# A change to a kernel

A Trainium2 kernel in raw Bass. Each change is traced through the code before it is run; then its result is given, and at the end why.

## The inputs

From the reference program:

~~~python
D_MODEL = 1024
BATCH = 1
SEQ = 512
DEPTH = 1
N_HEADS = 8
HEAD_DIM = 64
N_KV_GROUPS = 2
HEADS_PER_GROUP = N_HEADS // N_KV_GROUPS
ATTN_WIDTH = N_HEADS * HEAD_DIM
KV_WIDTH = N_KV_GROUPS * HEAD_DIM
CMP_BLOCK = 32
CMP_STRIDE = 16
CMP_HIDDEN = 128
SEL_BLOCK = 64
SEL_TOP = 16
WINDOW = 512
Q_CHUNK = 64
FORCE_BONUS = 1.0e4
NEG_INF = -1.0e30
CONV_CH = 512
CONV_WIDTH = 31
FFN_DIM = 2816
FFN_CONV_WIDTH = 3
NORM_EPS = 1e-6
IN_SIZES = (ATTN_WIDTH, KV_WIDTH, KV_WIDTH, KV_WIDTH, KV_WIDTH, KV_WIDTH, KV_WIDTH,
            3 * N_HEADS, 2 * CONV_CH, 2 * D_MODEL)
N_IN = sum(IN_SIZES)
DEPTH_2 = 2
GRID_W = 64
Q_BLOCK = 128
EPS = 1e-6
ROPE_THETA = 10000.0
A_HEADS = 8
A_KV_HEADS = 2
A_GROUPS = A_HEADS // A_KV_HEADS
A_Q = A_HEADS * HEAD_DIM
A_KV = A_KV_HEADS * HEAD_DIM
A_OUT = A_Q
B_HEADS = 8
B_NOPE = 64
B_ROPE = 32
B_V = 64
B_Q_LORA = 256
B_KV_LORA = 128
B_OUT = B_HEADS * B_V
C_HEADS = 16
C_KV_HEADS = 4
C_GROUPS = C_HEADS // C_KV_HEADS
WINDOW_2 = 128
def setup_inputs(seed=0):
    out = dict(first_inputs(seed))
    for name, value in second_inputs(seed + 1).items():
        if name != "x":
            out[name + "_2"] = value
    return out
def setup_inputs(seed=0):
    import zlib
    import numpy as np
    out = dict(_drawn_inputs(seed))
    spreads = {}
    factors = {'cmp_pe_k': 8.0,
     'cmp_pe_v': 2.926,
     'conv_dw_b': 3.756,
     'conv_ln_g': 2.813,
     'conv_ln_b': 7.92,
     'ffn_dw_b': 4.115,
     'norm_w_2': 8.0,
     'ada_b_2': 4.52,
     'a_q_norm_2': 8.0,
     'a_k_norm_2': 8.0,
     'b_q_lora_norm_2': 8.0,
     'b_kv_lora_norm_2': 8.0,
     'b_w_uq_2': 3.18,
     'b_w_uk_2': 3.374,
     'c_sink_2': 8.0,
     'final_norm_2': 2.842}
    for name, (base, spread) in spreads.items():
        noise = np.random.default_rng([zlib.crc32(name.encode()), seed]).standard_normal(out[name].shape)
        drawn = base * np.exp(spread * noise) if base else spread * noise
        out[name] = __import__('jax').numpy.asarray(drawn.astype(out[name].dtype))
    for name, factor in factors.items():
        out[name] = (out[name] * factor).astype(out[name].dtype)
    return out
~~~

## The kernel

This version passes the check below. Parts that the changes do not touch are left out, as marked.

~~~python
from contextlib import ExitStack
import numpy as np
import concourse.bass as bass
from concourse import mybir
F32 = mybir.dt.float32
F32R = mybir.dt.float32r
I32 = mybir.dt.int32
ACT = mybir.ActivationFunctionType
ALU = mybir.AluOpType
AX_X = mybir.AxisListType.X
P = 128
T = 512
TT = T // P
D = 1024
DC = D // P
EPS = 1e-6
NEG = -1.0e30
HEADS = 8
HD = 64
CMP_BLOCK, CMP_STRIDE = 32, 16
NCMP = (T - CMP_BLOCK) // CMP_STRIDE + 1
NCP = 32
TAPS = 31
CONV_CH = 512
CC = CONV_CH // P
# ... lines 26 to 31 left out
UNITS = (
# ... lines 33 to 50 left out
UNIT = {u: n for n, u in enumerate(UNITS)}
NU = len(UNITS)
WS = 5
# ... lines 54 to 66 left out
PREP_K = {12: 0, 13: 1, 20: 2, 24: 3}
PREP_Q = {11: 0, 13: 1, 21: 2, 25: 3}
PREP_R = {10: 0, 19: 1}
# ... lines 70 to 76 stand in the diff
def c_heads(p):
    a = p // 4 * 8 + p % 4
    return a, a + 4
def c_slope(h):
# ... lines 81 to 90 stand in the diff
ADA_UP = 2 * FC - ADA_AT
def fa_first(i):
    return (i - 20) // 2 if 20 <= i < 36 and i % 2 == 0 else None
# ... lines 94 to 96 left out
class Signal:
    def __init__(self, sem, name, known, found):
        self.sem, self.name, self.known, self.found, self.n = sem, name, known, found, 0
    def up(self, key, by=1):
        self.n += by
        self.found[(self.name, key)] = self.n
        return self.sem, by
    def at(self, key):
        return self.sem, self.known.get((self.name, key), 1)
class Banks:
    def __init__(self, tiles, signals, known, found):
        self.tiles, self.signals, self.known, self.found = tiles, signals, known, found
        self.last, self.turn = {}, {}
    def take(self, pe, pool, key):
        n = self.turn.get(pool, 0)
        self.turn[pool] = n + 1
        b = pool[n % len(pool)]
        if b in self.last:
            name, step = self.known.get(("freed", self.last[b]), ("sq_ready", "x"))
            pe.wait_ge(*self.signals[name].at(step))
        self.last[b] = key
        self.found[("bank", key)] = b
        return self.tiles[b]
    def of(self, key):
        return self.tiles[self.known.get(("bank", key), 0)]
    def freed(self, key, signal, step):
        self.found[("freed", key)] = (signal.name, step)
LIN, SC, TR, OB = (0, 1), (2, 3), (4, 5), (6, 7)
WIDE = LIN + SC
H_BANKS = (6, 7)
UP, CACT = (0, 1, 2, 3, 6, 7), (4, 5)
Q_BANKS = (1, 2, 0, 3)
# ... lines 129 to 135 stand in the diff
    with ctx:
        def sb(name, cols, dt=F32):
            return ctx.enter_context(nc.sbuf_tensor(name, [P] + list(cols), dt))
# ... lines 139 to 142 left out
        bank = Banks([ctx.enter_context(nc.psum_tensor(f"bank{b}", [P, 512], F32)) for b in range(8)],
                     signals, known, found)
        with nc.sbuf_tensor("h_first", [P, 16 * T], F32) as h_use:
# ... lines 146 to 148 left out
        with nc.sbuf_tensor("first", [P, 16 * T], F32) as first_use:
# ... lines 150 to 157 left out
        whi = sb("whi", [WS, D], F32R)
        with nc.sbuf_tensor("raw", [P, WS, D], F32) as raw:
            pass
        wlo = sb("wlo", [WS, D], F32R)
# ... lines 162 to 164 left out
        nmax, rsum, rinv = sb("nmax", [192]), sb("rsum", [192]), sb("rinv", [192])
        XB, AB = DC * T, 18048
        xbuf = sb("xbuf", [XB])
        with nc.sbuf_tensor("arena", [P, AB], F32) as arena:
# ... lines 169 to 175 left out
        xT = xbuf[:].rearrange("p (c t) -> p c t", c=DC)
        place = [0]
        def area(n, at=None):
# ... lines 179 to 184 left out
        def col(name, i=0, n=1):
            return cols[:, COLS[name][0] + i:COLS[name][0] + i + n]
# ... lines 187 to 194 left out
        distc = area(TT * NCP)
# ... lines 196 to 202 left out
        cp = area(768).rearrange("p (s n) -> p s n", s=3)
# ... lines 204 to 226 left out
        spread2 = area(T)
# ... lines 228 to 237 left out
        eckv, ekr = area(T), area(T)
# ... lines 239 to 261 left out
        rsb = hs[:, 0, :]
        shr = sb("shr", [2, DC, 2], F32R)
        rawb = statf[:, 340:346]
# ... lines 265 to 286 left out
        landed = [signal(f"landed{r}") for r in range(WS)]
        w_hi = signal("w_hi")
        w_split = signal("w_split")
        unit_done = signal("unit_done")
        pe_did = signal("pe_did")
# ... lines 292 to 294 left out
        sq_ready = signal("sq_ready")
        act_did = signal("act_did")
# ... lines 297 to 300 left out
        dve_did = signal("dve_did")
        sm_ready = signal("sm_ready")
        pool_did = signal("pool_did")
        stored = signal("stored")
# ... lines 305 to 315 left out
        def ab_scale(p, half, qt, n=1):
# ... lines 317 to 319 left out
        def c_window(qt):
            k0 = max(qt - 1, 0)
            return k0, min(qt + 1, TT - 1) - k0 + 1
        def pt_cols(p, half, qt):
            k0, nk = c_window(qt)
# ... lines 325 to 328 left out
        def p3c(i, half, sink=0):
# ... lines 330 to 335 left out
        def _(pe):
            mm = nc.tensor.matmul
            def h_parts(k):
                return hhi[:, k, :], hlo[:, k, :]
            def y_parts(k):
                return yhi(k), ylo(k)
            def unit(name, i, src=h_parts, first=None, inline=True, pool=WIDE, extra=None):
                u = UNIT[(name, i)]
                s = u % WS
                state = {}
                def piece(k):
                    if k == 0:
                        pe.wait_ge(w_split.sem, u + 1)
                        state["b"] = bank.take(pe, pool, (name, i))
                    if first:
                        pe.wait_ge(*first(k))
                    b = state["b"]
                    hi, lo = src(k)
                    for part, (w, x) in enumerate(((whi, hi), (whi, lo), (wlo, hi))):
                        m = mm(b[:, :], w[:, s, k * P:(k + 1) * P], x,
                               start=(k == 0 and part == 0), stop=(k == DC - 1 and part == 2))
                    if extra:
                        m = extra(k, s)
                    if k == DC - 1:
                        m.then_inc(*unit_done.up(u))
                if inline:
                    for k in range(DC):
                        piece(k)
# ... lines 364 to 371 stand in the diff
                return m
            def raw_units(tag, layer, units, src, sums_, spread_):
                def first_extra(k, s):
                    if k == 4:
# ... lines 376 to 378 left out
                    return bias(tag, layer, 0, k, s)
# ... lines 380 to 392 left out
            def sums(name, c, n, src=None, ready=None, pool=TR):
                pe.wait_ge(*(ready(c) if ready else sq_ready.at((name, c))))
                if c == 0:
                    bank.take(pe, pool, (name, "sum"))
                b = bank.tiles[found[("bank", (name, "sum"))]]
# ... lines 398 to 405 left out
            def sums_part(name, b, part, at=0):
                if part == 0:
                    pe.wait_ge(*dve_did.at((name, "acc", DC - 2)))
                    src = sq_sum[name]
                else:
                    pe.wait_ge(*sq_ready.at((name, DC - 1)))
                    src = sqt[:, known.get(("sqslot", (name, DC - 1)), 0), :]
                for tt in range(TT):
                    m = mm(b[:, at + tt:at + tt + 1], src[:, tt * P:(tt + 1) * P], ones[:, 0:1],
                           start=(part == 0 and at + tt == 0), stop=(part == 1), skip_group_check=True)
                return m
            def sums_once(name, part=None, pool=TR):
                for x in (0, 1) if part is None else (part,):
                    b = bank.take(pe, pool, (name, "sum")) if x == 0 else bank.tiles[found[("bank", (name, "sum"))]]
# ... lines 420 to 432 stand in the diff
            def n_scores(s):
                i, b, qt = n_steps[s]
# ... lines 435 to 439 left out
                banks = [bank.take(pe, N_S, ("S", "N", s, half)) for half in range(2)]
# ... lines 441 to 460 left out
                b = bank.tiles[found[("bank", ("O", "N", s // TT))]]
# ... lines 462 to 477 left out
            def cmp_scores(qt):
# ... lines 479 to 486 left out
                m.then_inc(*s_done.up(("cmp", qt)))
            def cmp_turn(qt):
                pe.wait_ge(*dve_did.at(("cmp", "p", qt)))
# ... lines 490 to 492 left out
                m.then_inc(*pt_done.up(("cmp", qt)))
            def cmp_values(i):
                pe.wait_ge(*ptc.at(("cmp", TT - 1)))
# ... lines 496 to 511 left out
                b = bank.tiles[found[("bank", ("conv", i))]]
# ... lines 513 to 606 left out
            for i in range(2 * FC):
                part = unit("up", i, src=y_parts, first=(lambda k: dve_did.at(("n2lo", k))) if i == 0 else None,
                            inline=False, pool=UP)
# ... lines 610 to 624 left out
            def down_rows(i):
                pe.wait_ge(w_split.sem, UNIT[("down", i)] + 1)
                pe.wait_ge(*dve_did.at(("fa", i)))
            for part in (2, 3, 7), (6, 4, 5, 1, 0):
                for i in range(2):
# ... lines 630 to 636 left out
                    if n == 0:
                        m.then_inc(*unit_done.up(UNIT[("down", i)]))
            for i in range(2, LATE):
# ... lines 640 to 642 left out
                m.then_inc(*unit_done.up(UNIT[("down", i)]))
# ... lines 644 to 646 left out
                b = bank.tiles[found[("bank", ("fe", "sum"))]]
# ... lines 648 to 656 left out
            for n in range(DC):
                for i in range(LATE if n >= 2 else FC - 1, FC):
                    m = down_block(i, n)
                    if n == DC - 1:
                        m.then_inc(*unit_done.up(UNIT[("down", i)]))
                    elif i == FC - 1:
                        m.then_inc(*pe_did.up(("down", n)))
            def head_sums(c):
                pe.wait_ge(*sq_ready.at(("qk", c)))
                if c == 0:
                    bank.take(pe, TR, ("qk", "sum"))
                b = bank.tiles[found[("bank", ("qk", "sum"))]]
                for tt in range(TT):
                    m = mm(b[:, tt * 10 + 2 * c:tt * 10 + 2 * c + 2],
                           sqt[:, known.get(("sqslot", ("qk", c)), 0), tt * P:(tt + 1) * P], sel2[:, :],
# ... lines 672 to 678 stand in the diff
            for c in range(5):
                unit(*(("eq", c) if c < 4 else ("ek", 0)), pool=E_BANKS)
                if c == 0:
# ... lines 682 to 684 left out
            unit("ev", 0, pool=E_BANKS)
# ... lines 686 to 739 left out
                b = bank.tiles[found[("bank", ("O", "AB", p))]]
# ... lines 741 to 761 left out
            def key_prep(j):
                b = bank.take(pe, C_R, ("KN", j))
                mm(b[:, :], uk[:, j * P:(j + 1) * P], eckv[:, :], start=True, stop=True).then_inc(*pe_did.up(("KN", j)))
# ... lines 765 to 775 left out
            eout = {}
            for i in range(n + 4):
# ... lines 778 to 798 left out
                for j, k0, k1 in EOUT_FIRST.get(i, ()):
                    if k0 == 0:
                        eout[j] = unit("eout", j, src=e_parts, first=lambda k: dve_did.at(("ey", k)), inline=False,
                                       pool=EOUT_BANKS)
                    for k in range(k0, k1):
                        eout[j](k)
            for j in range(len(eout)):
                eout[j](DC - 1)
            for i in range(len(eout), DC):
                unit("eout", i, src=e_parts, pool=EOUT_REST)
# ... lines 809 to 815 stand in the diff
                unit("ov", i, pool=O_BANKS)
            turn_unit("ov", 0, otmp[:, 0, :])
            unit("og", 0, pool=C_FILL[1:])
            turn_unit("ov", 1, otmp[:, 1, :])
            def c_scores(i):
                p, qt = c_steps[i]
                k0, nk = c_window(qt)
                banks = [bank.take(pe, C_S, ("S", i, half)) for half in range(2)]
# ... lines 824 to 838 left out
            def c_values(i):
# ... lines 840 to 849 left out
                for kt in (qt - 1,) if qt < TT - 1 else (qt - 1, qt):
                    q0 = max(kt - 1, 0)
                    nq = min(kt + 1, TT - 1) - q0 + 1
                    for half in range(2):
                        g = p // 4 * 2 + half
                        m = mm(b[64 * half:64 * half + 64, q0 * P:(q0 + nq) * P], ov[:, kt, g * HD:(g + 1) * HD],
                               pt_c(p, half, kt, q0 - kt + 1, nq), start=(kt == 0), stop=(kt == TT - 1),
                               skip_group_check=True)
# ... lines 858 to 863 stand in the diff
                    c_scores(i)
                if i < n - TT:
                    part = unit("og", i // TT + 1, inline=False, pool=C_FILL) if i % TT == 0 else part
                    for k in range(3 * (i % TT), min(3 * (i % TT) + 3, DC)):
                        part(k)
                if 2 <= i < n + 2:
# ... lines 870 to 879 stand in the diff
            g.memset(ident[:, :], 0.0).then_inc(*pool_did.up("ident0"))
            g.memset(ones[:, :], 1.0).then_inc(*pool_did.up("ones"))
            g.memset(sel2[:, :], 0.0).then_inc(*pool_did.up("sel0"))
            pool.wait_ge(*pool_did.at("sel0"))
            g.memset(sel2[0:64, 0:1], 1.0).then_inc(*pool_did.up("sel1"))
            g.memset(sel2[64:128, 1:2], 1.0).then_inc(*pool_did.up("sel2"))
# ... lines 886 to 899 stand in the diff
                    split(u // WS, u % WS)
                if end // WS > turn:
                    with pool.Fori(turn, end // WS, 1) as at:
                        for s in range(WS):
                            split(at, s)
                for u in range(max(end // WS * WS, first), end):
                    split(u // WS, u % WS)
            def split_part(u, part):
                s = u % WS
                if part == 0:
                    pool.wait_ge(landed[s].sem, u // WS * 16 + 16)
# ... lines 911 to 919 stand in the diff
                p, qt = c_steps[i]
                pool.wait_ge(*dve_did.at(("C", "rinv", i)))
# ... lines 922 to 924 left out
                        .then_inc(*p_norm.up(("C", i, half)))
            def c_sink(i):
# ... lines 927 to 934 stand in the diff
            for i in range(len(c_steps)):
                c_norm(i)
                if i + 3 < len(c_steps):
                    c_sink(i + 3)
# ... lines 939 to 944 stand in the diff
            def load(turn, s, wait):
                if wait:
                    sp.wait_ge(unit_done.sem, turn * WS + (s + 1 - WS))
                u = turn * WS + s
                src = d["w"][bass.ds(u, 1)] if wait else d["w"][u:u + 1]
                sp.dma_start(raw[:, s, :], src.rearrange("a p n -> (a p) n")).then_inc(landed[s].sem, 16)
            load(0, 0, False)
            for c in range(0, DC, 2):
                sp.dma_start(xT[:, c, :], d["xT"][c]).then_inc(*xload[c].up(0, 16))
            load(0, 1, False)
            sp.dma_start(cols[:, DC:], d["cols"][:, DC:]).then_inc(*loaded.up("cols", 16))
            for s in range(2, WS):
                load(0, s, False)
            with sp.Fori(1, NU // WS, 1) as turn:
                for s in range(WS):
# ... lines 960 to 969 stand in the diff
            sqn = [0]
            def square(name, c, src, ready, scale=1.0):
# ... lines 972 to 984 left out
                A(sqt[:, s, :], src, ACT.Square, scale=scale).then_inc(*sq_ready.up((name, c)))
# ... lines 986 to 993 left out
            def raw_high(tag, c, src, gain, ready):
                act.wait_ge(*ready)
                A(src(c)[0], xT[:, c, :], ACT.Copy, scale=gain).then_inc(*act_did.up((tag, "rhi", c)))
            def rms_copy(tag):
                act.wait_ge(*pe_did.at((tag, "spread")))
                A(rsb, bank.of((tag, "spread"))[:, :], ACT.Copy).then_inc(*act_did.up((tag, "rsb")))
            def raw_add(unit_, x):
                act.wait_ge(*dve_did.at((*unit_, "scaled")))
                b = bank.of(unit_)[:, :]
                A(b, b, ACT.Identity, bias=rawb[:, x:x + 1]).then_inc(*act_did.up((*unit_, "added")))
                act.wait_ge(*act_did.at((*unit_, "added")))
            def h_high(name, first=0, n=DC, shift=None):
                for c in range(first, n):
                    act.wait_ge(*dve_did.at((name, "hs", c)))
                    if shift is None:
                        A(hhi[:, c, :], h_bank(c), ACT.Copy).then_inc(*act_did.up((name, "hhi", c)))
# ... lines 1010 to 1012 left out
            for c in range(1, DC, 2):
                act.dma_start(xT[:, c, :], d["xT"][c]).then_inc(*xload[c].up(0, 16))
# ... lines 1015 to 1017 left out
            for c in range(DC):
# ... lines 1019 to 1022 left out
                if c == 0:
                    A(bank.tiles[ACC_BANK][:, :], xT[:, c, :], ACT.Square).then_inc(*act_did.up(("n1", "sq0")))
# ... lines 1025 to 1029 left out
            act.dma_start(distc, d["distc"]).then_inc(*tables_load.up("dist", 16))
# ... lines 1031 to 1060 left out
            for i in range(4):
                if i == 2:
                    act.wait_ge(*dve_did.at("cubic"))
                    A(gel[:, 0, 256:256 + 4 * NCP], gel[:, 0, 128:128 + 4 * NCP], ACT.Tanh,
                      scale=0.7978845608028654).then_inc(*act_did.up("gelu"))
# ... lines 1066 to 1182 left out
            def ffn_conv(i):
# ... lines 1184 to 1186 left out
                A(ua[:, i % 4, :], bank.of(("up", i))[:, :], ACT.Identity,
                  scale=col("ffw", order_up(i) * 3 + 2), bias=col("ffb", order_up(i)))\
# ... lines 1189 to 1276 left out
            A(qkr[:, 8, :], ek, ACT.Copy).then_inc(*act_did.up("ekhi"))
            gate_tanh("ega", 1)
            gate_tanh("ega", 2)
            def ab_exp(s):
                p, qt = ab_steps[s]
                for half in range(2):
                    x = n_col(p, half, qt)
                    act.wait_ge(*sm_ready.at(("AB", s)))
                    A(abp[:, s % 3, half, :], abp[:, s % 3, half, :], ACT.Exp, bias=nmax[:, x:x + 1],
                      scale=ab_scale(p, half, qt), accum_out=rsum[:, x:x + 1]).then_inc(*p_ready.up(("AB", s, half)))
# ... lines 1287 to 1294 left out
            def prep_copy(name, i, dst, rows):
                act.wait_ge(*pe_did.at((name, i)))
                A(dst, bank.of((name, i))[0:rows, :], ACT.Copy).then_inc(*act_did.up((name, i)))
                bank.freed((name, i), act_did, (name, i))
            def prep_high(name, j, to):
# ... lines 1300 to 1302 left out
                A(to[j % 2][0], bank.of((name, j))[:, :], ACT.Copy).then_inc(*act_did.up((name, j)))
            n = len(ab_steps)
            for i in range(n + 7):
# ... lines 1306 to 1318 left out
                if i - 3 in PREP_R:
                    j = PREP_R[i - 3]
                    act.wait_ge(*dve_did.at(("QR", j, "rope")))
                    A(QR[j][0], QRraw[j], ACT.Copy).then_inc(*act_did.up(("QR", j, "hi")))
                if i == KEY_ROPE + 3:
                    act.wait_ge(*dve_did.at(("KR", "rope")))
                    A(KR[0], ekr[:, :], ACT.Copy).then_inc(*act_did.up(("KR", "hi")))
                if i % 2 and i < 2 * len(AB_FILL):
                    gate_tanh(*AB_FILL[i // 2])
                if i >= 8 and (i - 8) % TT == 0:
                    p = (i - 8) // TT
                    act.wait_ge(*dve_did.at(("AB", "y", p)))
                    A(yhi(p) if p < 4 else qkr[:, p - 4, :], sqt[:, p % 2, :], ACT.Copy, scale=0.5)\
                        .then_inc(*act_did.up(("AB", "yhi", p)))
# ... lines 1333 to 1338 stand in the diff
            act.dma_start(distC, d["distC"]).then_inc(*tabload.up("distC", 16))
            for i in range(DC):
                if i < len(RAW_O):
                    raw_add(RAW_O[i], 3 + i)
                evac("oq", i, yhi(i), scale=col("qsc", i))
# ... lines 1344 to 1352 left out
            def og_evac(i):
                act.wait_ge(*unit_done.at(UNIT[("og", i)]))
                if i >= 3:
                    act.wait_ge(*dve_did.at(("C", "y", i - 3)))
                A(osg[:, i % 3, :], bank.of(("og", i))[:, :], ACT.Tanh, scale=0.5).then_inc(*act_did.up(("og", i)))
            def c_exp(i):
                p, qt = c_steps[i]
                for half in range(2):
                    x = c_col(p, half, qt)
                    act.wait_ge(*sm_ready.at(("C", i, half)))
                    act.wait_ge(*pool_did.at(("C", "sink", i)))
                    A(p3c(i, half, 1), p3c(i, half, 1), ACT.Exp, bias=nmax[:, x:x + 1],
                      scale=-1.0, accum_out=rsum[:, x:x + 1]).then_inc(*p_ready.up(("C", i, half)))
            def c_copy(i):
                p, qt = c_steps[i]
                k0, nk = c_window(qt)
# ... lines 1369 to 1376 left out
            for i in range(n + 5):
# ... lines 1378 to 1383 left out
                if i >= 8 and (i - 8) % TT == 0:
                    p = (i - 8) // TT
                    act.wait_ge(*dve_did.at(("C", "y", p)))
# ... lines 1387 to 1393 stand in the diff
            def link(ins):
                ins.then_inc(*dve_did.up(("link", dve_did.n)))
                dve.wait_ge(dve_did.sem, dve_did.n)
# ... lines 1397 to 1400 left out
            def inverse_root(y, b, n, key=None):
                v, t = b[:, 128:128 + n], b[:, 192:192 + n]
                if key in ROOTS:
                    V.reciprocal(t, v).then_inc(*dve_did.up((key, "square")))
                    dve.wait_ge(*act_did.at((key, "root")))
# ... lines 1406 to 1417 left out
            def add_square(name, c):
                x = sqt[:, known.get(("sqslot", (name, c)), 0), :]
                dve.wait_ge(*sq_ready.at((name, c)))
# ... lines 1421 to 1425 left out
            def raw_low(tag, c, src, gain):
                hi, lo = src(c)
                dve.wait_ge(*act_did.at((tag, "rhi", c)))
                V.scalar_tensor_tensor(lo, xT[:, c, :], gain, hi.bitcast(F32), ALU.mult, ALU.subtract)\
                    .then_inc(*dve_did.up((tag, "rlo", c)))
            def raw_scale(tag, unit_, j, x):
                dve.wait_ge(*unit_done.at(UNIT[unit_]))
                link(V.tensor_reduce(rawb[:, x:x + 1], bank.of((tag, "bias", j))[:, 0:2], AX_X, ALU.add))
                bank.freed((tag, "bias", j), dve_did, ("link", dve_did.n - 1))
                dve.wait_ge(*act_did.at((tag, "rsb")))
                b = bank.of(unit_)[:, :]
                V.tensor_tensor(b, b, rsb, ALU.mult).then_inc(*dve_did.up((*unit_, "scaled")))
            def h_split(name, src, gain, shift=None, first=0, n=DC + 1):
                dve.wait_ge(*pe_did.at((name, "spread")))
                b = bank.of((name, "spread"))
                for c in range(first, n):
                    if c < DC:
                        if c >= 2:
                            dve.wait_ge(*dve_did.at((name, "h", c - 2)))
                        V.scalar_tensor_tensor(h_bank(c), src(c), gain(c), b[:, :], ALU.mult, ALU.mult)\
# ... lines 1446 to 1448 left out
                    if c >= 1:
                        k = c - 1
                        dve.wait_ge(*act_did.at((name, "hhi", k)))
                        if shift is None:
                            V.tensor_tensor(hlo[:, k, :], h_bank(k), hhi[:, k, :].bitcast(F32),
                                            ALU.subtract).then_inc(*dve_did.up((name, "h", k)))
# ... lines 1455 to 1458 left out
            def raw_split(tag, units, x, gain, shift):
                src = lambda c: xT[:, c, :]
# ... lines 1461 to 1476 left out
            for c in range(DC):
# ... lines 1478 to 1481 left out
                if c and c < DC - 1:
                    acc = bank.tiles[ACC_BANK][:, :]
                    dve.wait_ge(*act_did.at(("n1", "sq0")))
                    dve.wait_ge(*sq_ready.at(("n1", c)))
# ... lines 1486 to 1494 left out
            def conv_scale(i):
                dve.wait_ge(*unit_done.at(UNIT[("conv", i)]))
                dve.wait_ge(*act_did.at(("n1", "rsb")))
# ... lines 1498 to 1506 left out
            TAPS_FIRST = (1, 1, 4, 1)
            steps = [(k, c) for c in range(CC) for k in range(TAPS - 1, TAPS - 1 - TAPS_FIRST[c], -1)]
# ... lines 1509 to 1518 left out
            def taps(n):
                for k, c in steps[:n]:
                    tap(k, c)
                del steps[:n]
# ... lines 1523 to 1626 left out
            def n_max(s):
# ... lines 1628 to 1630 left out
                for half in range(2):
# ... lines 1632 to 1634 left out
                    V.tensor_tensor_reduce(np_[:, s % 3, half, 0:L], bank.of(("S", "N", s, half))[:, 0:L],
                                           dist[:, T - L:T], -n_slope(i + 4 * half), 3.0e38, ALU.add, ALU.min,
                                           nmax[:, x:x + 1]).then_inc(*sm_ready.up(("N", s, half)))
# ... lines 1638 to 1655 left out
            def n_add_cmp(i):
                dve.wait_ge(*act_did.at(("cmp", "o", i)))
                V.tensor_tensor(nacc(i), nacc(i), ncmp(i), ALU.add).then_inc(*dve_did.up(("N", "o", i)))
            def o_low(i):
                dve.wait_ge(*act_did.at(("ohi", i)))
# ... lines 1661 to 1677 stand in the diff
                r = rinv[:, x:x + 8]
                dve.wait_ge(*p_ready.at(("cmp", qt)))
                link(V.tensor_reduce(rsum[:, x:x + 8], c3, AX_X, ALU.add))
# ... lines 1681 to 1685 left out
                V.tensor_tensor(c3, c3, r.unsqueeze(2).to_broadcast([P, HEADS, NCP]), ALU.mult)\
                    .then_inc(*dve_did.up(("cmp", "p", qt)))
# ... lines 1688 to 1711 left out
            def low_z(c):
                dve.wait_ge(*act_did.at(("zhi", c)))
                V.scalar_tensor_tensor(ylo(4 + c), cacc[:, c, :], 0.5, yhi(4 + c).bitcast(F32),
                                       ALU.mult, ALU.subtract).then_inc(*dve_did.up(("y", 4 + c)))
            n = len(n_steps)
            for i in range(n + 7):
# ... lines 1718 to 1725 left out
                if i >= 7 and (i - 7) % TT == 0 and i < n + 7:
                    n_out((i - 7) // TT)
                if i + 1 in N_HIGH:
# ... lines 1729 to 1736 stand in the diff
            var_rstd()
            for c in range(CC):
                scale_z(c)
# ... lines 1740 to 1743 left out
            def merged_low(i):
                dve.wait_ge(*act_did.at(("mhi", i)))
                V.scalar_tensor_tensor(hlo[:, i, :], merged[:, i, :], 0.5, hhi[:, i, :].bitcast(F32),
                                       ALU.mult, ALU.subtract).then_inc(*dve_did.up(("m", i)))
            for i in range(DC):
                dve.wait_ge(*unit_done.at(UNIT[("y", i)]))
# ... lines 1750 to 1763 left out
            for i in range(DC):
                dve.wait_ge(*unit_done.at(UNIT[("wout", i)]))
# ... lines 1766 to 1772 left out
                V.scalar_tensor_tensor(ylo(i), xT[:, i, :], col("n2g", i), yhi(i).bitcast(F32),
                                       ALU.mult, ALU.subtract).then_inc(*dve_did.up(("n2lo", i)))
# ... lines 1775 to 1792 left out
            def fa_low(i):
                dve.wait_ge(*act_did.at(("fhi", i)))
                V.scalar_tensor_tensor(hlo[:, i % DC, :], fa[:, i, :], 0.5, hhi[:, i % DC, :].bitcast(F32),
                                       ALU.mult, ALU.subtract).then_inc(*dve_did.up(("fa", i)))
            def ffn_scale(i):
                dve.wait_ge(*unit_done.at(UNIT[("up", i)]))
# ... lines 1799 to 1801 left out
                V.tensor_tensor(b[:, :], b[:, :], spread2, ALU.mult).then_inc(*dve_did.up(("un", i)))
# ... lines 1803 to 1818 left out
            dve.wait_ge(*act_did.at("spread2"))
# ... lines 1820 to 1848 left out
            for i in range(DC):
                if i < DC - 1:
                    dve.wait_ge(*pe_did.at(("down", i)))
                else:
                    dve.wait_ge(*unit_done.at(UNIT[("down", FC - 1)]))
# ... lines 1854 to 1860 left out
            raw_low("e", DC - 1, raw_e, fgn[:, DC - 1:DC])
            def norm_in_place(name, gain, key):
# ... lines 1863 to 1869 stand in the diff
            dve.wait_ge(*pe_did.at(("fe", "sum")))
            b = bank.of(("fe", "sum"))
            v, w = b[:, 128:128 + 2 * TT], stat[:, 2, 0:TT]
            link(V.tensor_scalar(v[:, 0:TT], b[:, 0:TT], 1.0 / D, EPS, ALU.mult, ALU.add))
            link(V.tensor_scalar(w, v[:, 0:TT], EPS * D, None, ALU.mult))
            link(V.tensor_tensor(w, b[:, TT:2 * TT], w, ALU.add))
            link(V.tensor_scalar(v[:, TT:2 * TT], w, 1.0 / D, None, ALU.mult))
# ... lines 1877 to 1927 left out
            V.tensor_tensor(qkr[:, 9, :], ek, qkr[:, 8, :].bitcast(F32), ALU.subtract).then_inc(*dve_did.up("eklo"))
# ... lines 1929 to 1939 left out
                    link(V.tensor_tensor_reduce(abp[:, s % 3, half, :], bank.of(("S", "AB", s, half))[:, :], zero, 1.0,
                                                -3.0e38, ALU.add, ALU.max, nmax[:, x + half:x + half + 1]))
# ... lines 1942 to 2043 left out
            def c_max(i):
                p, qt = c_steps[i]
                k0, nk = c_window(qt)
# ... lines 2047 to 2052 left out
                    V.tensor_tensor_reduce(p3c(i, half), bank.of(("S", i, half))[:, 0:nk * P],
                                           distC[:, j0:j0 + nk * P], -c_slope(h), nsink[:, h:h + 1],
                                           ALU.add, ALU.min, nmax[:, x:x + 1])\
# ... lines 2056 to 2100 left out
def kernel(**inputs):
# ... lines 2102 to 2106 left out
        return np.concatenate(blocks, axis=1)
    w_in = a["w_in"][0]
    at = np.cumsum([0, 512, 128, 128, 128, 128, 128, 128, 24, 1024, 2048])
    col = lambda w, start, n=P: w[:, start:start + n]
    pair = lambda w, start, h0, h1: cat(col(w, start + h0 * HD, HD), col(w, start + h1 * HD, HD))
    up, down = a["ffn_w_up"][0], a["ffn_w_down"][0]
# ... lines 2113 to 2179 left out
    end = np.arange(NCP)[None, None, :] * CMP_STRIDE + CMP_BLOCK - 1
    distc = np.where((t >= end) & (np.arange(NCP) < NCMP)[None, None, :], end - t, NEG)\
# ... lines 2182 to 2188 left out
    half = np.arange(P)[:, None] % 32
# ... lines 2190 to 2218 left out
~~~

## The check

Each version is built for the chip and then run in the instruction-level simulator with its race detector on. The run must end, and the outputs must be finite and agree with the reference within bounds. A version can fail by a data race, a semaphore race, a deadlock, NaN or inf, wrong values, a read of memory that it has not written, or a refusal by the build. The simulator fills memory that was never written with NaN and refuses most reads of bytes that still belong to an earlier tile. The race detector takes semaphore waits and drains, with what follows from them, as order. Queue order serves between TensorE's matmuls and transposes, except in the row-tile case below; on another engine it does not order a compute instruction's write after an earlier compute instruction's read, whatever the distance. It also counts as data races, when nothing orders them, two engines on one PSUM bank and 32-partition quadrant, reads included; two matmuls from different row tiles of one tiling mode into one bank and quadrant; and two Pool instructions in which different Q7 cores both read or both write the same 16 partitions, the cores being counted from each operand's start partition. A wait on an engine's compute instruction covers its earlier compute instructions. Most reads of SBUF or PSUM bytes last written under another tensor's name are refused, padding included.

## Change 1, to the kernel above

~~~diff
--- before.py
+++ after.py
@@ -70,7 +70,12 @@
 KEY_ROPE = 1
 AB_FILL = [("ega", 3), ("egb", 0), ("egb", 1), ("egb", 2), ("egb", 3)]
 EOUT_FIRST = {32: ((0, 0, 3),), 33: ((0, 3, 6),), 34: ((1, 0, 7), (0, 6, 7)), 35: ((2, 0, 7),)}
-TAPS_LIGHT = 12
+OOUT_FIRST = {28: ((0, 0, 2),), 29: ((0, 2, 4),), 30: ((0, 4, 6),), 31: ((1, 0, 3),), 32: ((1, 3, 6),), 33: ((2, 0, 3),),
+              34: ((2, 3, 6), (0, 6, 7)), 35: ((1, 6, 7), (2, 6, 7))}
+OOUT_BANKS, OOUT_REST = (0, 3, 7), (1, 2, 0, 3)
+Z_POOL = (0, 1, 2)
+Z_STORE = (3, 4, 0, 5, 1, 6, 7, 2)
+TAPS_AT = (1, 1, 1, 1, 4, 1, 3, 1, 2, 1, 3, 2, 3, 3, 3, 2, 3, 2, 3, 1, 3, 2, 3, 2, 3, 3, 3, 1, 3, 2, 3, 2, 2, 2)
 CMP_S, CMP_TURN, CMP_O, N_HIGH = (1, 3, 5, 7), (5, 7, 9, 11), (13, 15, 16, 17), (18, 20, 28, 36)
 def n_slope(h):
     return 2.0 ** -(h + 1)
@@ -81,10 +86,11 @@
     return 2.0 ** (-8.0 * (h + 1) / C_HEADS)
 def order_up(i):
     return i // 2 + (i % 2) * FC
-RAW_BANKS, BIAS_BANK = (0, 1, 2), (3,)
+RAW_BANKS, BIAS_BANK = (0, 1, 2), ((3,), (4,))
 CONV_BANKS, XG_BANKS, ACC_BANK, CONV_FIRST = (0, 1, 2, 3, 4), (5, 6), 7, 4
 E_BANKS = (3, 0, 1, 2)
-O_BANKS = (3, 0, 1, 2, 3, 0, 1, 2)
+O_BANKS = (3, 0, 1, 2)
+ACT_HIGH = (("eout", 5), ("eout", 6), ("eout", 7))
 RAW_E, RAW_O = (("ecq", 0), ("ecq", 1), ("eckv", 0)), (("oq", 0), ("oq", 1), ("oq", 2))
 ROOTS = ("n1", "fe", "o", "z")
 ADA_AT = 4
@@ -129,7 +135,7 @@
 N_FILL, N_S, N_O = (0,), (1, 2), (3, 6)
 EOUT_BANKS, EOUT_REST = (0, 1, 2), (3, 0, 1, 2)
 AB_FILL_BANK, AB_S, AB_O = (0,), (1, 2), (3, 6)
-C_FILL, C_S, C_T, C_O, C_R = (0, 3), (1, 2), (4, 5), (6,), (7,)
+C_FILL, C_S, C_T, C_O, C_R = (3, 0), (1, 2), (4, 5), (6,), (7,)
 def program(nc, d, out, known):
     found = {}
     ctx = ExitStack()
@@ -364,8 +370,8 @@
                 return piece
             def bias(tag, layer, j, k, s):
                 if k == 0:
-                    bank.take(pe, BIAS_BANK, (tag, "bias", j))
-                b = bank.tiles[BIAS_BANK[0]]
+                    bank.take(pe, BIAS_BANK[j // 2], (tag, "bias", j))
+                b = bank.tiles[BIAS_BANK[j // 2][0]]
                 for w in (whi, wlo):
                     m = mm(b[:, 0:2], w[:, s, k * P:(k + 1) * P], shr[:, layer, k, :],
                            start=(k == 0 and w is whi), stop=(k == DC - 1 and w is wlo), skip_group_check=True)
@@ -420,13 +426,13 @@
                     m = sums_part(name, b, x)
                 if x:
                     m.then_inc(*pe_did.up((name, "sum")))
-            def spread(name, c0, pool=TR, at=0):
+            def spread(name, c0, pool=TR, at=0, key="spread"):
                 pe.wait_ge(*dve_did.at((name, "stat")))
-                b = bank.take(pe, pool, (name, "spread"))
+                b = bank.take(pe, pool, (name, key))
                 for tt in range(TT):
                     m = mm(b[:, tt * P:(tt + 1) * P], stat[:, c0, at + tt:at + tt + 1].to_broadcast([P, P]),
                            ident[:, :], start=True, stop=True)
-                m.then_inc(*pe_did.up((name, "spread")))
+                m.then_inc(*pe_did.up((name, key)))
             def norm(name, c0=0):
                 stats(name, DC)
                 spread(name, c0)
@@ -672,7 +678,7 @@
                            start=(c == 0 and tt == 0), stop=(c == 4), skip_group_check=True)
                 m.then_inc(*pe_did.up(("qk", "sum", c)))
             raw_units("e", 0, RAW_E, raw_e, double_sums, lambda: spread("e", 0, at=TT))
-            unit("ekr", 0, first=lambda k: dve_did.at(("e", "h", k)), pool=TR)
+            unit("ekr", 0, first=lambda k: dve_did.at(("e", "h", k)), pool=E_BANKS)
             spread("f", 0)
             sums("cq", 0, 2)
             sums("cq", 1, 2)
@@ -809,7 +815,7 @@
             raw_units("o", 1, RAW_O, raw_o, lambda part: sums_once("o", part), lambda: spread("o", 0))
             for i in range(len(RAW_O), DC):
                 unit("oq", i, first=(lambda k: dve_did.at(("o", "h", k))) if i == len(RAW_O) else None,
-                     pool=TR if i == len(RAW_O) else O_BANKS)
+                     pool=O_BANKS)
             for i in range(2):
                 unit("ok", i, pool=O_BANKS)
             for i in range(2):
@@ -858,6 +864,7 @@
                 if qt == TT - 1:
                     m.then_inc(*pv_done.up(("C", p)))
             n = len(c_steps)
+            oout = {}
             pe.wait_ge(*dve_did.at(("oklo", 1)))
             for i in range(n + 4):
                 if i < n:
@@ -870,10 +877,19 @@
                     c_turn(i - 2)
                 if 3 <= i < n + 3:
                     c_values(i - 3)
-            for i in range(DC):
-                unit("oout", i, src=y_parts, first=(lambda k: dve_did.at(("oy", k))) if i == 0 else None)
+                for j, k0, k1 in OOUT_FIRST.get(i, ()):
+                    if k0 == 0:
+                        oout[j] = unit("oout", j, src=y_parts, first=lambda k: dve_did.at(("oy", k)), inline=False,
+                                       pool=OOUT_BANKS)
+                    for k in range(k0, k1):
+                        oout[j](k)
+            for j in range(len(oout)):
+                oout[j](DC - 1)
+            for i in range(len(oout), DC):
+                unit("oout", i, src=y_parts, pool=OOUT_REST)
             sums_once("z")
             spread("z", 0)
+            spread("z", 0, key="spread2")
         @block.gpsimd
         def _(pool):
             g = nc.gpsimd
@@ -886,14 +902,17 @@
             pool.wait_ge(*pool_did.at("sel2"))
             g.affine_select(out=ident[:, :], in_=ident[:, :], compare_op=ALU.not_equal, fill=1.0, base=0,
                             pattern=[[-1, P]], channel_multiplier=1).then_inc(*pool_did.up("const"))
+            def low_half(s, half):
+                at = slice(half * D // 2, (half + 1) * D // 2)
+                return g.tensor_tensor(wlo[:, s, at], raw[:, s, at], whi[:, s, at].bitcast(F32), ALU.subtract)
             def split(turn, s):
                 pool.wait_ge(landed[s].sem, turn * 16 + 16)
                 g.tensor_tensor(whi[:, s, 0:2], raw[:, s, 0:2], ones[:, :], ALU.mult)
                 g.tensor_scalar(whi[:, s, 2:D], raw[:, s, 2:D], 1.0, 1.0, ALU.mult, ALU.mult)\
                     .then_inc(w_hi.sem, 1)
                 pool.wait_ge(w_hi.sem, turn * WS + (s + 1))
-                g.tensor_tensor(wlo[:, s, :], raw[:, s, :], whi[:, s, :].bitcast(F32), ALU.subtract)\
-                    .then_inc(w_split.sem, 1)
+                low_half(s, 0)
+                low_half(s, 1).then_inc(w_split.sem, 1)
             def splits(first, end):
                 turn = -(-first // WS)
                 for u in range(first, min(turn * WS, end)):
@@ -911,9 +930,8 @@
                     g.tensor_tensor(whi[:, s, 0:2], raw[:, s, 0:2], ones[:, :], ALU.mult)
                     g.tensor_scalar(whi[:, s, 2:D], raw[:, s, 2:D], 1.0, 1.0, ALU.mult, ALU.mult).then_inc(w_hi.sem, 1)
                     return
-                at = slice((part - 1) * D // 2, part * D // 2)
                 pool.wait_ge(w_hi.sem, u + 1)
-                m = g.tensor_tensor(wlo[:, s, at], raw[:, s, at], whi[:, s, at].bitcast(F32), ALU.subtract)
+                m = low_half(s, part - 1)
                 if part == 2:
                     m.then_inc(w_split.sem, 1)
             def c_norm(i):
@@ -927,8 +945,14 @@
                 a, b = c_heads(c_steps[i][0])
                 g.tensor_copy(p3[:, i % 3, :, 3 * P:3 * P + 1], nsink[:, a:b + 1:4].unsqueeze(2))\
                     .then_inc(*pool_did.up(("C", "sink", i)))
+            splits(0, UNIT[ACT_HIGH[0]])
+            for unit_ in ACT_HIGH:
+                u = UNIT[unit_]
+                pool.wait_ge(w_hi.sem, u + 1)
+                low_half(u % WS, 0)
+                low_half(u % WS, 1).then_inc(w_split.sem, 1)
             end = UNIT[("og", 0)] + WS
-            splits(0, end)
+            splits(UNIT[ACT_HIGH[-1]] + 1, end)
             pool.wait_ge(*dve_did.at("nsink"))
             for i in range(3):
                 c_sink(i)
@@ -939,6 +963,9 @@
                 if i % TT:
                     split_part(end + i // TT, i % TT - 1)
             splits(end + len(c_steps) // TT, NU)
+            pool.wait_ge(*act_did.at(("z", "rsb")))
+            for c in Z_POOL:
+                g.tensor_tensor(xT[:, c, :], xT[:, c, :], rsb, ALU.mult).then_inc(*pool_did.up(("res", c)))
         @block.sync
         def _(sp):
             sp.dma_start(cols[:, 0:DC], d["cols"][:, 0:DC]).then_inc(*n1g_load.up("n1g", 16))
@@ -960,10 +987,10 @@
                     load(turn, s, True)
             for s in range(NU % WS):
                 load(NU // WS, s, True)
-            for i in range(DC):
-                sp.wait_ge(*dve_did.at(("res", i)))
+            for i in Z_STORE:
+                sp.wait_ge(*(pool_did if i in Z_POOL else dve_did).at(("res", i)))
                 sp.dma_start(out[i], xT[:, i, :]).then_inc(*stored.up(i, 16))
-            sp.wait_ge(*stored.at(DC - 1))
+            sp.wait_ge(*stored.at(Z_STORE[-1]))
         @block.scalar
         def _(act):
             A = nc.scalar.activation
@@ -1333,6 +1360,12 @@
             for i in range(DC):
                 raw_high("o", i, raw_o, gn[:, 1, i:i + 1], dve_did.at(("x3", i)))
                 square("o", i, xT[:, i, :], None)
+                if i == 2:
+                    for unit_ in ACT_HIGH:
+                        u = UNIT[unit_]
+                        act.wait_ge(landed[u % WS].sem, u // WS * 16 + 16)
+                        act.wait_ge(w_hi.sem, u)
+                        A(whi[:, u % WS, :], raw[:, u % WS, :], ACT.Copy).then_inc(w_hi.sem, 1)
             root("o")
             rms_copy("o")
             o_shift = lambda c: modc[:, 1, c:c + 1]
@@ -1387,7 +1420,12 @@
                     A(yhi(p), otmp[:, p % 2, :], ACT.Copy, scale=0.5).then_inc(*act_did.up(("C", "yhi", p)))
             for i in range(DC):
                 square("z", i, xT[:, i, :], dve_did.at(("x4", i)))
+                if i in Z_POOL:
+                    act.wait_ge(*sq_ready.at(("z", i)))
+                    A(xT[:, i, :], xT[:, i, :], ACT.Copy, scale=col("fn", i)).then_inc(*act_did.up(("z", "gain", i)))
             root("z")
+            act.wait_ge(*pe_did.at(("z", "spread2")))
+            A(rsb, bank.of(("z", "spread2"))[:, :], ACT.Copy).then_inc(*act_did.up(("z", "rsb")))
         @block.vector
         def _(dve):
             V = nc.vector
@@ -1661,17 +1699,18 @@
                 V.tensor_tensor(ylo(i), nacc(i), yhi(i).bitcast(F32), ALU.subtract).then_inc(*dve_did.up(("y", i)))
             def cmp_max(qt):
                 x = 128 + qt * 8
-                S, c3 = bank.of(("S", "cmp", qt)), cp[:, qt % 3, :].rearrange("p (h n) -> p h n", h=HEADS)
+                S = bank.of(("S", "cmp", qt))[:, 0:256].rearrange("p (h n) -> p h n", h=HEADS)
+                c3 = cp[:, qt % 3, :].rearrange("p (h n) -> p h n", h=HEADS)
                 dve.wait_ge(*s_done.at(("cmp", qt)))
+                link(V.tensor_tensor(S, S, distc[:, qt * NCP:(qt + 1) * NCP].unsqueeze(1).to_broadcast([P, HEADS, NCP]),
+                                     ALU.add))
+                link(V.tensor_reduce(nmax[:, x:x + 8], S, AX_X, ALU.max))
+                link(V.tensor_tensor(S, S, nmax[:, x:x + 8].unsqueeze(2).to_broadcast([P, HEADS, NCP]), ALU.subtract))
                 if qt >= 3:
                     dve.wait_ge(*pt_done.at(("cmp", qt - 3)))
-                link(V.tensor_tensor(c3, S[:, 0:256].rearrange("p (h n) -> p h n", h=HEADS),
-                                     distc[:, qt * NCP:(qt + 1) * NCP].unsqueeze(1).to_broadcast([P, HEADS, NCP]), ALU.add))
-                bank.freed(("S", "cmp", qt), dve_did, ("link", dve_did.n - 1))
-                link(V.tensor_reduce(nmax[:, x:x + 8], c3, AX_X, ALU.max))
-                link(V.tensor_tensor(c3, c3, nmax[:, x:x + 8].unsqueeze(2).to_broadcast([P, HEADS, NCP]), ALU.subtract))
-                V.tensor_tensor(c3, c3, col("slope8", 0, HEADS).unsqueeze(2).to_broadcast([P, HEADS, NCP]), ALU.mult)\
+                V.tensor_tensor(c3, S, col("slope8", 0, HEADS).unsqueeze(2).to_broadcast([P, HEADS, NCP]), ALU.mult)\
                     .then_inc(*sm_ready.up(("cmp", qt)))
+                bank.freed(("S", "cmp", qt), sm_ready, ("cmp", qt))
             def cmp_norm(qt):
                 x = 128 + qt * 8
                 c3 = cp[:, qt % 3, :].rearrange("p (h n) -> p h n", h=HEADS)
@@ -1729,8 +1768,8 @@
                     n_add_cmp(N_HIGH.index(i + 1))
                 if i - 1 in N_HIGH:
                     o_low(N_HIGH.index(i - 1))
-                if i < n:
-                    taps(1 if i < TAPS_LIGHT else -(-len(steps) // (n - i)))
+                if i <= len(TAPS_AT):
+                    taps(TAPS_AT[i] if i < len(TAPS_AT) else len(steps))
             neg_mean()
             for c in range(CC):
                 center(c)
@@ -1863,7 +1902,7 @@
                 dve.wait_ge(*pe_did.at((name, "sum")))
                 rstd(name, 0, 1.0 / D)
                 dve.wait_ge(*pe_did.at((name, "spread")))
-                for c in range(DC):
+                for c in range(len(Z_POOL), DC):
                     V.scalar_tensor_tensor(xT[:, c, :], xT[:, c, :], gain(c), bank.of((name, "spread"))[:, :],
                                            ALU.mult, ALU.mult).then_inc(*dve_did.up((key, c)))
                 bank.freed((name, "spread"), dve_did, (key, DC - 1))
~~~

### Trace

1. The hunks in order.
 - Constants: `OOUT_FIRST`, `OOUT_BANKS` (0,3,7), `OOUT_REST`, `Z_POOL`, `Z_STORE`, `TAPS_AT`, `ACT_HIGH`; `BIAS_BANK` becomes ((3,),(4,)); `O_BANKS` is shortened; `C_FILL` is (3,0).
 - PE: `bias` picks its bank by `j // 2`; `spread` gains a key; `ekr` uses `E_BANKS`; the fourth `oq` uses `O_BANKS`; `oout` is interleaved with the C loop; a second z spread is added.
 - Pool: `low_half` splits the low product in two; three eout units have only their low half there; residual multiplies on xT chunks 0 to 2.
 - SP: store order. ACT: high halves of three units, z gain, z rsb.
 - DVE: `cmp_max` works in PSUM; the tap schedule changes; the final norm starts at chunk 3.

2. Bias banks. `RAW_E` and `RAW_O` hold three units, so j runs 0, 1, 2: banks 3, 3, 4. For j=1, `take` waits on the freed step of bias 0, recorded in `raw_scale` by `bank.freed((tag, "bias", j), dve_did, ...)`. If j=1's take precedes the PE's own release of the spread, DVE's wait `act_did.at((tag, "rsb"))` stands after the link, so the bias read itself does not need rsb. Visible `first_extra` handles j=0 through `bias(tag, layer, 0, k, s)` and j=1, 2 are in left-out lines. Bank 4 also belongs to `TR`, used by sums and spread. `take` keys `last` by bank number across pools, so a TR take of bank 4 after bias 2 waits on that bias. Whether a TR take of bank 4 can stand between bias 2 and its release in a cycle depends on left-out lines of `raw_units`. DVE executes `raw_scale` in units order after the statistic; its order is partly left out.

3. `ekr` on `E_BANKS` (3,0,1,2): turn 0 gives bank 3, last held by bias 1, freed by DVE's link. The following four `eq` and `ek` take 0, 1, 2, 3, 0, then `ev` takes 1. Banks 0, 1, 2 held `ecq` 0, `ecq` 1, `eckv`. Their evacuations belong to the raw path. `EOUT_REST` and others key by their own tuple; `E_BANKS`, `EOUT_REST` and the new `O_BANKS` can be equal tuples: `E_BANKS` (3,0,1,2) equals `O_BANKS` and `EOUT_REST`, so they share `turn`. Does a shared turn break anything? `take` only rotates further and waits for the last user; `bank.of` reads `known`. `E_BANKS` takes 10 (ekr, 4 eq, ek, ev, ega 0, 1, 2), `EOUT_REST` takes 5, so `O_BANKS` starts at turn 15, bank 2: oq3 at bank 2, oq4..7 at 3,0,1,2, ok 3,0, ov 1,2. Bank 3 held bias 1, freed. Bank 0 held oq 0; raw_add and evac for it precede. All follow by recorded freed steps.

4. `C_FILL` (3,0): `og` 0 uses `C_FILL[1:]` = (0,), last ok 1. In the loop og 1 takes 3, og 2 takes 0, and so on to og 7 taking 3. With `n` = 32 steps (`p` to 7, TT=4), `i < n - TT` = 28: og i//4+1 for i to 27 finishes og 7 at i=27, pieces 3*3=9 exceeding DC, so 0..2, 3..5, 6..7. `OOUT_FIRST` starts at i=28, so no overlap of fills.

5. `oout` 0 takes `OOUT_BANKS` bank 0, last og 6; oout 1 at i=31 takes bank 3, last og 7; oout 2 at i=33 takes bank 7, the `C_R` bank. Who used bank 7 last? `C_R` in the printed code serves `key_prep`, and the freed step guards only such takes; the `o` layer's `h_split` uses bank 7 later through `H_BANKS`, and PE's waits on `("o", "h", k)` before `oq` 3 cover that use. Is og 7's evacuation blocked by oout 1? ACT's `og_evac(7)` waits `("C","y",4)`, a C step finished around i=28. No dependence on later PE work at i=31 appears: chain p=4's values end at i=22.
 Unit count: pieces for oout 0: 0..2, 2..4, 4..6, then (0,6,7) at 34, then 7 at the end. oout 1: 0..3, 3..6, 6..7, 7. oout 2: same. Each covers 0..7 once.
 The `first=lambda k: dve_did.at(("oy", k))`: piece k needs y of pair k. Is the y available without later PE steps? `c_values(i-3)` completes pair p at i = 4p+3+3 = 4p+6. Pair 5 completes at i=26, and piece 5 is asked at i=30; pair 6 completes at 30, piece 6 at 34; pair 7 at 34, piece 7 after the loop. ACT yhi for p occurs at i=4p+8 in its own loop: p=6 at 32, p=5 at 28. DVE and ACT at those indices need PE work up to about the same index: ACT at i=32 for p=6 may first perform c_copy/c_exp of steps near i=31, 30, which need scores issued by PE at i≤31. PE at i=34 has issued all these. For pair 5, ACT at 28 needs PE through about 28, and PE asks at i=30. No cycle there. The slot w_split for oout 0 needs Pool: `split_part(end + i // TT, ...)` has end = UNIT(og 0)+5, so og 5..., with further units split for i up to 31: end+7 = og 0+12 = oout 4. oout 0 is og 0+8, so i//4=3, split from Pool steps 13 to 15. Slot reuse needs unit u-5 done: og 3. Order is comfortable. oout 1's release of slots: oout 0 finishes only after the loop, and oout 5 needs it; Pool's loop only reaches oout 4 (needs og 7, done at 27). No cycle, since `splits(end + 8)` starts after the c_norm loop.

6. Bias order of `unit_done`: it is `up(u)` count per unit, and the load waits `unit_done.sem ≥ turn*WS+s+1-WS`. oout 0, 1, 2 finish in order through `oout[j](DC-1)`. Closed.

7. `w_hi` order. For ACT_HIGH u, ACT waits `w_hi.sem ≥ u`, performs, increments to u+1. Pool waits `w_hi ≥ u+1`, then low halves. eout 5's whi slot was last read by unit u-5; ACT waits landed, which follows the load waiting on unit_done u-5. Next unit 8: Pool's split increments w_hi only after waiting for w_hi of eout 7, hence ordered. raw is read by ACT and Pool only, with the load after unit_done.
 `splits(0, UNIT[eout 5])` runs whole turns in a `Fori`, then the leftover; `splits(eout7+1, end)` starts with turn = ceil(first/5), leftover first, and `first` guards the tail. Deadlock check: ACT reaches this at i==2 of the "o" raw_high loop, which waits `("x3", 2)`: DVE adding eout 0, 1, 2. PE needs eout 5 split only after eout 3, 4. x3 0..2 needs eout 0..2 only, whose splits precede. Closed. ACT Copy writing F32R from raw fp32: the kernel already writes hhi by `ACT.Copy`, so legal. Rounding: the low half subtracts the actual whi, so exact pairing.

8. `low_half` unsynchronised first half: the w_split increment sits on the second half. The check states that a wait on an engine's compute instruction covers its earlier compute instructions. Closed; the old split_part did the same halves across calls. Both halves write disjoint bytes.

9. z tail. ACT for c in 0..2: square z reads xT, waits sq_ready of it, overwrites xT in place scaled by fn. Other readers of xT c? x4 written by DVE; stats sums for z use `add_square` on sqt, or perhaps bank; `sums_once` reads sq_sum. Pool waits `("z","rsb")`, a later ACT instruction, which covers the gains. `rsb` is `hs[:, 0, :]`: its earlier readers, DVE raw_scale for "o" and possibly h users, precede by z's chain through DVE's stat. PE's second spread: pool TR, takes bank 5 or 4 distinct from the first by rotation; rsb copy on ACT reads spread2's bank while DVE reads spread's: different banks. `stat[:, c0]` is unchanged between. rsb f32, Pool operands all SBUF, legal. Gain: DVE uses `gain(c)`; Pool chunks use col "fn" c. Presence of "fn" in COLS lies in left-out lines; the old gain lambda is hidden as well.
 Stores: each waits the right signal. The last is `stored.at(Z_STORE[-1])`, cumulative 128 in order, since up is called in the same order; the total needs every store. `pool_did` counts of res are monotone on one queue.
 `norm_in_place(name, gain, key)`: is it used once? Only z at the end presumably; "fe" has its own code.

10. `cmp_max` in PSUM: S is written in place by DVE, fp32; `tensor_tensor` has one PSUM input, S, and SBUF distc or nmax. `tensor_reduce` reads PSUM. Links order each. The last write c3 waits pt_done(qt-3), as before. The bank is freed by sm_ready, whose count is DVE's: PE waits on it. Could another engine touch the bank? PE's next take waits. sm_ready is raised also by N steps on the same engine, monotone. Could holding the bank until pt_done(qt-3) deadlock? The old version released the bank after the same wait, so the dependence is on the same event plus DVE's own work.

11. `TAPS_AT` has 34 entries; n=16 or 32 n_steps. Loop runs range(n+7); `i <= 34` with remainder at i=34 requires n+7 > 34: n_steps with 8 chunks... `n_steps[s]` unpacks i, b, qt and `s // TT` names O; N_HIGH reaches 36 via `i+1`/`i-1`, so i ≥ 37 occurs, which makes n ≥ 31. The remainder tap runs. Tap indices in order; center follows the loop. Sum of entries: 1·4+4+1+3+1+2+1+3+2=21, then 3+3+3+2+3+2+3+1=20, 41; 3+2+3+2+3+3+3+1=20, 61; 3+2+3+2+2+2=14, 75. Steps total 4·31 minus what left-out lines consume; `steps[:n]` is safe with any count, and `taps(len(steps))` empties it.

12. The riskiest new access is ACT's in-place scaling of xT 0..2 against later readers; it is closed by the sq_ready wait and by Pool's wait on `("z","rsb")`. The hidden order in `raw_units` around bank 4 remains the largest uncertainty, with a deadlock the likely form if any. The printed lines show no fault, so a pass is forecast.

Verdict before the run: it passes the check (chance of passing: 71 in 100).

### Result

The version passed the check. It also gave the right result on a Trainium2 chip.

## Why change 1 passed

A near version failed with a data race:

~~~text
PsumBankConflict: PSUM bank conflict (core 0): DVE READ(bank3) and the earlier PE WRITE(bank3) both use PSUM bank 3, partitions 0-31, and nothing orders them: the earlier instruction is PE instruction #3653 and engine DVE is only synchronized with PE instructions through #3643.
Prior Instruction I-4332 :  PE Matmult out=[dt.float32@bank3_set+2:[[512, 128], [1, 2]]] in=[dt.float32r@shr_set+2:[[32, 128], [1, 2]], dt.float32r@wlo_set+3200:[[5120, 128], [1, 128]]] start_tensor_calc=False stop_tensor_calc=False tile_size=(128, 128) tile_position=(0, 0) 
[cut]
~~~

From that version to this one (the hunks that bear on the fault; 6 others are left out):

~~~diff
--- before.py
+++ after.py
@@ -87,8 +87,8 @@
 def order_up(i):
     return i // 2 + (i % 2) * FC
-RAW_BANKS, BIAS_BANK = (0, 1, 2), (3,)
+RAW_BANKS, BIAS_BANK = (0, 1, 2), ((3,), (4,))
 CONV_BANKS, XG_BANKS, ACC_BANK, CONV_FIRST = (0, 1, 2, 3, 4), (5, 6), 7, 4
 E_BANKS = (3, 0, 1, 2)
-O_BANKS = (3, 0, 1, 2, 3, 0, 1, 2)
+O_BANKS = (3, 0, 1, 2)
 ACT_HIGH = (("eout", 5), ("eout", 6), ("eout", 7))
 RAW_E, RAW_O = (("ecq", 0), ("ecq", 1), ("eckv", 0)), (("oq", 0), ("oq", 1), ("oq", 2))
@@ -370,9 +370,9 @@
                 return piece
             def bias(tag, layer, j, k, s):
-                if k == 0 and j == 0:
-                    bank.take(pe, BIAS_BANK, (tag, "bias"))
-                b = bank.tiles[BIAS_BANK[0]]
+                if k == 0:
+                    bank.take(pe, BIAS_BANK[j // 2], (tag, "bias", j))
+                b = bank.tiles[BIAS_BANK[j // 2][0]]
                 for w in (whi, wlo):
-                    m = mm(b[:, 2 * j:2 * j + 2], w[:, s, k * P:(k + 1) * P], shr[:, layer, k, :],
+                    m = mm(b[:, 0:2], w[:, s, k * P:(k + 1) * P], shr[:, layer, k, :],
                            start=(k == 0 and w is whi), stop=(k == DC - 1 and w is wlo), skip_group_check=True)
                 return m
@@ -1468,7 +1469,6 @@
             def raw_scale(tag, unit_, j, x):
                 dve.wait_ge(*unit_done.at(UNIT[unit_]))
-                link(V.tensor_reduce(rawb[:, x:x + 1], bank.of((tag, "bias"))[:, 2 * j:2 * j + 2], AX_X, ALU.add))
-                if j == len(RAW_E) - 1:
-                    bank.freed((tag, "bias"), dve_did, ("link", dve_did.n - 1))
+                link(V.tensor_reduce(rawb[:, x:x + 1], bank.of((tag, "bias", j))[:, 0:2], AX_X, ALU.add))
+                bank.freed((tag, "bias", j), dve_did, ("link", dve_did.n - 1))
                 dve.wait_ge(*act_did.at((tag, "rsb")))
                 b = bank.of(unit_)[:, :]
~~~

The easiest place to break was the bias sums in bank 3, filled by PE one raw unit at a time and read by DVE. The near version took the bank once, `if k == 0 and j == 0`, and put unit j in columns `2 * j:2 * j + 2`. Before it reduces the bias, DVE's `raw_scale` for unit 0 waits only for that unit's `unit_done`, while PE goes on into the next bias.

The message fits: the write starts at `bank3_set+2`, so j=1; `shr_set+2` is layer 0, k=1; `wlo_set+3200` is slot 3, k=1. DVE was synchronized through #3643, the write is #3653. The DVE instruction is cut, but the numbers fit unit 0's `tensor_reduce`: a raw unit issues five matmuls per k, three of its own and two of the bias, so the `wlo` bias write of k=1 is the tenth matmul after unit 0's last, and #3653 is ten after #3643. Disjoint columns do not help: the check counts two engines on one bank and quadrant, reads included, and the Trainium skill's PSUM page reports such collisions on the chip.

Here `bank.take(pe, BIAS_BANK[j // 2], (tag, "bias", j))` runs for each unit. Unit 1 returns to bank 3 only after unit 0's reduction, which `bank.freed((tag, "bias", j), ...)` records. That link precedes the wait for `rsb`. Unit 1's reduction follows that wait, so unit 2 goes to bank 4, likely so that PE need not wait for it; that order is in left-out lines.

The trace in hindsight. Step 2 decided it: it gives banks 3, 3, 4 and finds the `take` of bias 1 waiting on the freed step of bias 0. It looked there for a cycle, though, and did not say that the removed hazard was PE writing bank 3 while DVE reads it.

Step 4 is false in "finishes `og` 7 at i=27": its last pieces, 6 and 7, are issued at i=26, and at i=27 `range(9, 8)` is empty. Step 5 repeats it in "needs og 7, done at 27". Its "finished around i=28" is loose too: ACT's loop already waits for `("C", "y", 4)` at i=24. Step 7's "Next unit 8" is false as an eout index, since those end at 7.

The pass settles step 2's doubt about a cycle over bank 4. Steps 2, 3, 5, 9 and 11 rested partly on left-out lines.

To carry over. When several PE results share one PSUM bank and quadrant that another engine reads in between, check that each later write waits for the previous read, even where the columns are disjoint, and that this wait does not depend on later PE work.
